# A change to a kernel

A Trainium2 kernel in Tile for eight cores. Each change is traced through the code before it is run; then its result is given, and at the end why.

## The reference

~~~python
import math
import jax, jax.numpy as jnp
from jax import lax
import numpy as np
D_MODEL = 1024
BATCH = 1
SEQ = 2048
DEPTH = 1
N_HEADS = 16
HEAD_DIM = D_MODEL // N_HEADS
N_MIXERS = 2
CHUNK = 64
LEFT_CHUNKS = 8
BAND = (LEFT_CHUNKS + 1) * CHUNK
REL_CLIP = 128
N_REL = (CHUNK - 1) + REL_CLIP + 1
Q_BLOCK = 128
D_FF = int(math.ceil(D_MODEL * 8 / 3 / 256) * 256)
N_A_LAYERS = (DEPTH + N_MIXERS - 1) // N_MIXERS
RMS_EPS = 1e-6
kernel_name = "hybrid_chunkattn_stickbreak_trunk"
def rms_norm(x, g):
    xf = x.astype(jnp.float32)
    y = xf * lax.rsqrt(jnp.mean(xf * xf, axis=-1, keepdims=True) + RMS_EPS)
    return (y * g.astype(jnp.float32)).astype(x.dtype)
def split_heads(h, w_qkv):
    b, s, _ = h.shape
    qkv = (h @ w_qkv).reshape(b, s, 3, N_HEADS, HEAD_DIM)
    qkv = jnp.transpose(qkv, (2, 0, 3, 1, 4))
    return qkv[0], qkv[1], qkv[2]
def merge_heads(o):
    b, h, s, d = o.shape
    return jnp.transpose(o, (0, 2, 1, 3)).reshape(b, s, h * d)
def chunk_relpos_attention(h, w_qkv, w_o, rel_bias):
    b, s, _ = h.shape
    n_chunks = s // CHUNK
    q, k, v = split_heads(h, w_qkv)
    i_idx = np.arange(CHUNK)[:, None]
    j_idx = np.arange(BAND)[None, :]
    rel = np.clip(LEFT_CHUNKS * CHUNK + i_idx - j_idx, -(CHUNK - 1), REL_CLIP) + (CHUNK - 1)
    bias = jnp.take(rel_bias, jnp.asarray(rel, dtype=jnp.int32), axis=1).astype(jnp.float32)
    scale = 1.0 / math.sqrt(HEAD_DIM)
    outs = []
    for c in range(n_chunks):
        k0 = max(0, (c - LEFT_CHUNKS) * CHUNK)
        k1 = (c + 1) * CHUNK
        n_keys = k1 - k0
        q_blk = q[:, :, c * CHUNK:(c + 1) * CHUNK]
        sc = jnp.einsum('bhqd,bhkd->bhqk', q_blk, k[:, :, k0:k1]).astype(jnp.float32) * scale
        sc = sc + bias[None, :, :, BAND - n_keys:]
        p = jax.nn.softmax(sc, axis=-1).astype(v.dtype)
        outs.append(jnp.einsum('bhqk,bhkd->bhqd', p, v[:, :, k0:k1]))
    o = jnp.concatenate(outs, axis=2)
    return merge_heads(o) @ w_o
def stick_breaking_attention(h, w_qkv, w_o):
    b, s, _ = h.shape
    q, k, v = split_heads(h, w_qkv)
    scale = 1.0 / math.sqrt(HEAD_DIM)
    outs = []
    for qb in range(s // Q_BLOCK):
        n_keys = (qb + 1) * Q_BLOCK
        q_blk = q[:, :, qb * Q_BLOCK:(qb + 1) * Q_BLOCK]
        z = jnp.einsum('bhqd,bhkd->bhqk', q_blk, k[:, :, :n_keys]).astype(jnp.float32) * scale
        t_pos = qb * Q_BLOCK + np.arange(Q_BLOCK)
        causal = jnp.asarray((np.arange(n_keys)[None, :] < t_pos[:, None])[None, None])
        log_keep = jnp.where(causal, jax.nn.log_sigmoid(-z), 0.0)
        suffix = lax.cumsum(log_keep, axis=3, reverse=True) - log_keep
        a = jnp.where(causal, jnp.exp(jax.nn.log_sigmoid(z) + suffix), 0.0).astype(v.dtype)
        outs.append(jnp.einsum('bhqk,bhkd->bhqd', a, v[:, :, :n_keys]))
    o = jnp.concatenate(outs, axis=2)
    return merge_heads(o) @ w_o
def swiglu(h, w_gate, w_up, w_down):
    return (jax.nn.silu(h @ w_gate) * (h @ w_up)) @ w_down
def setup_float32(seed: int = 0) -> dict:
    key = jax.random.key(0)
    ks = jax.random.split(key, 12)
    d, f = D_MODEL, D_FF
    nrm = lambda k, shape, fan: jax.random.normal(k, shape, jnp.float32) * (fan ** -0.5)
    gain = lambda k: 1.0 + 0.02 * jax.random.normal(k, (DEPTH, d), jnp.float32)
    return {
        "x": jax.random.normal(ks[0], (BATCH, SEQ, d), jnp.float32),
        "g_pre_mix": gain(ks[1]),
        "g_post_mix": gain(ks[2]),
        "w_qkv": nrm(ks[3], (DEPTH, d, 3 * d), d),
        "w_o": nrm(ks[4], (DEPTH, d, d), d),
        "rel_bias": 0.5 * jax.random.normal(ks[5], (N_A_LAYERS, N_HEADS, N_REL), jnp.float32),
        "g_pre_ffn": gain(ks[6]),
        "g_post_ffn": gain(ks[7]),
        "w_gate": nrm(ks[8], (DEPTH, d, f), d),
        "w_up": nrm(ks[9], (DEPTH, d, f), d),
        "w_down": nrm(ks[10], (DEPTH, f, d), f),
    }
def reference_float32(x, g_pre_mix, g_post_mix, w_qkv, w_o, rel_bias, g_pre_ffn, g_post_ffn, w_gate, w_up, w_down):
    for i in range(DEPTH):
        h = rms_norm(x, g_pre_mix[i])
        if i % N_MIXERS == 0:
            m = chunk_relpos_attention(h, w_qkv[i], w_o[i], rel_bias[i // N_MIXERS])
        else:
            m = stick_breaking_attention(h, w_qkv[i], w_o[i])
        x = x + rms_norm(m, g_post_mix[i])
        h = rms_norm(x, g_pre_ffn[i])
        x = x + rms_norm(swiglu(h, w_gate[i], w_up[i], w_down[i]), g_post_ffn[i])
    return x
_drawn_inputs = setup_float32
def setup_float32(seed=0):
    import zlib
    import numpy as np
    out = dict(_drawn_inputs(seed))
    spreads = {}
    factors = {'g_post_mix': 3.414, 'g_pre_ffn': 3.305, 'g_post_ffn': 4.957}
    for name, (base, spread) in spreads.items():
        noise = np.random.default_rng([zlib.crc32(name.encode()), seed]).standard_normal(out[name].shape)
        drawn = base * np.exp(spread * noise) if base else spread * noise
        out[name] = __import__('jax').numpy.asarray(drawn.astype(out[name].dtype))
    for name, factor in factors.items():
        out[name] = (out[name] * factor).astype(out[name].dtype)
    return out
def setup_inputs():
    return {k: jnp.asarray(v).astype(jnp.bfloat16) for k, v in setup_float32(0).items()}
def reference(**inputs):
    out = reference_float32(**{k: v.astype(jnp.float32) for k, v in inputs.items()})
    return jax.tree.map(lambda v: v.astype(jnp.bfloat16), out)
~~~

## The kernel

This version passes the check below. Lines that stand in the diff are not repeated here, as marked.

~~~python
import numpy as np
import concourse.bass as bass
import concourse.tile as tile
from concourse import mybir
from concourse.libnrt import (
    PhysicalAddress,
    get_dma_mask_from_physical,
    logical_to_physical_core_id,
)
BF = mybir.dt.bfloat16
F32 = mybir.dt.float32
ACT = mybir.ActivationFunctionType
ALU = mybir.AluOpType
EPS = 1e-6
H = 16
FF = 2816
NF = 22
def input_shard_spec():
    return {"x": (None, ("core_a", "core_b", "hbm"), None)}
def _peer(arm, r):
    lg = arm.logical - arm.logical % 8 + r
    me = logical_to_physical_core_id(arm.logical, arm.node_id_4, trn_type="TRN2")
    phys = logical_to_physical_core_id(lg, arm.node_id_4, trn_type="TRN2")
    pa = PhysicalAddress.from_phys(phys)
    return dict(
        pid=pa.pnc,
        routing_id=pa.rid,
        dma_engine_mask=get_dma_mask_from_physical(me, phys),
    )
def _inc(arm, src):
    lg = arm.logical - arm.logical % 8 + src
    me = logical_to_physical_core_id(arm.logical, arm.node_id_4, trn_type="TRN2")
    phys = logical_to_physical_core_id(lg, arm.node_id_4, trn_type="TRN2")
    return bin(get_dma_mask_from_physical(phys, me)).count("1")
def kernel(tc, ins, outs):
    nc = tc.nc
    out = outs[0]
    x_d, wqkv_d, wo_d = ins["x"], ins["w_qkv"], ins["w_o"]
    GROUPS = [list(range(8))]
    POOL, SP = mybir.EngineType.Pool, mybir.EngineType.SP
    from contextlib import ExitStack
    es = ExitStack()
    with es:
        sb = es.enter_context(tc.sbuf_pool(name="sb", bufs=1))
        dr = es.enter_context(
            tc.tile_pool(name="dr", bufs=1, space=bass.MemoryType.DRAM)
        )
        ps = es.enter_context(tc.psum_pool(name="ps", bufs=1))
        def T(name, shape, dtype, offset):
            return sb.tile(shape, dtype, name=name, offset=offset)
        WK, WV, WQ, WO, GA, UP, REST = 0, 16384, 32768, 49152, 65536, 110592, 155648
        cur = [REST]
        def R(name, shape, dtype):
            n = int(np.prod(shape[1:])) * (4 if dtype == F32 else 2)
            o = cur[0]
            cur[0] += (n + 31) // 32 * 32
            t = T(name, shape, dtype, o)
            return t
        wk = T("wk", [128, 8, 1024], BF, WK)
        wv = T("wv", [128, 8, 1024], BF, WV)
        wq = T("wq", [128, 8, 1024], BF, WQ)
        wo = T("wo", [128, 8, 1024], BF, WO)
        x_sb = R("x_sb", [128, 2, 1024], BF)
        act0_off = cur[0]
        cur[0] += 5632
        hT = T("hT", [128, 8, 256], BF, act0_off)
        x2 = [x_sb[:, i, :] for i in range(2)]
        gpm = R("gpm", [128, 1024], BF)
        qbd_off = cur[0]
        qbd = R("qbd", [128, 2, 8, 2, 128], BF)
        kt_own = R("kt_own", [128, 8, 256], BF)
# ... lines 72 to 77 stand in the diff
        gT = R("gT", [128, 16], F32)
        stat = R("stat", [128, 64], F32)
# ... lines 80 to 163 stand in the diff
                    nc.tensor.matmul(
# ... lines 165 to 188 stand in the diff
            else:
# ... lines 190 to 196 stand in the diff
                        rhs=wv[:, k, n * 512 : (n + 1) * 512], start=(k == 0), stop=(k == 7),
                    )
                dst = v_own[:, t, n * 8 : (n + 1) * 8, 0:64]
                src = va[:].rearrange("p (h d) -> p h d", d=64)
                if n:
# ... lines 202 to 217 stand in the diff
            for arm in tc.SwitchCoreId([POOL], n=256):
                rank = arm.logical % 8
                if rank == 7:
                    cc.wait_entry_barrier(synchronizes=[kt_halo[:], v_halo[:]])
                for i, (own, halo) in enumerate(((kt_own, kt_halo), (v_own, v_halo))):
# ... lines 223 to 235 stand in the diff
            return kt_own[:, m, (i - 4) * 128 : (i - 3) * 128]
        def v_tile(i, h):
# ... lines 238 to 352 stand in the diff
            with tc.collective(
                replica_groups=GROUPS, shared_outs=[recv[rt][:]], sems=1, alternate_barrier_sems=True
            ) as cc:
                for arm in tc.SwitchCoreId([POOL, SP], n=256):
                    rank = arm.logical % 8
                    if rank:
                        cc.remote_dma(
                            recv[rt][:, rank - 1, :], oo[rt][:], remote_sem=cc.sems[0], **_peer(arm, 0)
                        )
                    else:
                        nc.sync.dma_start(out=out_v[:, 0, rt, :], in_=oo[rt][:])
                        inc = sum(_inc(arm, s) for s in range(1, 8))
# ... lines 365 to 395 stand in the diff
~~~

## The check

Each version is built for the chip and then run in the instruction-level simulator with its race detector on. The run must end, and the outputs must be finite and agree with the reference within bounds. A version can fail by a data race, a semaphore race, a deadlock, NaN or inf, wrong values, a read of memory that it has not written, or a refusal by the build. The simulator fills memory that was never written with NaN and refuses most reads of bytes that still belong to an earlier tile. Tile gives a tile its slot at its first write; tiles of one tag take their slots in the order in which the code first writes them, while other ready work may be reordered; a deadlock over slots is found when the kernel is built. The race detector takes semaphore waits and drains, with what follows from them, as order. Queue order serves between TensorE's matmuls and transposes, except in the row-tile case below; on another engine it does not order a compute instruction's write after an earlier compute instruction's read, whatever the distance. It also counts as data races, when nothing orders them, two engines on one PSUM bank and 32-partition quadrant, reads included; two matmuls from different row tiles of one tiling mode into one bank and quadrant; and two Pool instructions in which different Q7 cores both read or both write the same 16 partitions, the cores being counted from each operand's start partition. A wait on an engine's compute instruction covers its earlier compute instructions. Most reads of SBUF or PSUM bytes last written under another tensor's name are refused, padding included.

## Change 1, to the kernel above

~~~diff
--- before.py
+++ after.py
@@ -72,6 +72,7 @@
         kt_halo = R("kt_halo", [128, 2, 8, 256], BF)
         v_own = R("v_own", [128, 2, H, 65], BF)
         v_halo = R("v_halo", [128, 2, 2, H, 65], BF)
+        eb_off = cur[0]
         eb = R("eb", [128, H, 2, 128], BF)
         ident = R("ident", [128, 128], BF)
         anti = R("anti", [128, 128], BF)
@@ -80,84 +81,80 @@
         eps_t = R("eps_t", [128, 1], F32)
         mhalf = R("mhalf", [128, 1], F32)
         assert cur[0] <= 212800, cur[0]
+        def after(inst, *others):
+            for o in others:
+                tc.add_manual_dep(
+                    inst.ins, o.ins.name,
+                    mybir.DependencyInfo(mybir.DependencyClass.Sync, mybir.DependencyReason.DATA),
+                    reason="bound the loads in flight",
+                )
+        stream = []
+        def load(dst, src, ahead=3):
+            d = nc.sync.dma_start(out=dst, in_=src)
+            if len(stream) >= ahead:
+                after(d, stream[-ahead])
+            stream.append(d)
+        rb = T("rb", [H, 192], BF, GA)
+        ext = T("ext", [H, 384], BF, GA + 512)
+        nb = T("nb", [H, 1], F32, GA + 2048)
+        graw = T("graw", [16, 128], BF, GA + 4096)
         x_v = x_d[0].rearrange("(t p) c -> p t c", p=128)
+        wqkv_v = wqkv_d[0].rearrange("(k p) c -> p k c", p=128)
         nc.sync.dma_start(out=x_sb[:, 0, :], in_=x_v[:, 0, :])
         nc.scalar.dma_start(out=x_sb[:, 1, :], in_=x_v[:, 1, :])
-        wqkv_v = wqkv_d[0].rearrange("(k p) c -> p k c", p=128)
-        for w, c0 in ((wk, 1024), (wv, 2048), (wq, 0)):
-            for k0 in (0, 4):
-                nc.sync.dma_start(
-                    out=w[:, k0 : k0 + 4, :],
-                    in_=wqkv_v[:, k0 : k0 + 4, c0 : c0 + 1024],
-                )
-        wo_v = wo_d[0].rearrange("(k p) c -> p k c", p=128)
-        nc.sync.dma_start(out=wo[:], in_=wo_v)
+        for k0 in (0, 4):
+            nc.sync.dma_start(out=wk[:, k0 : k0 + 4, :], in_=wqkv_v[:, k0 : k0 + 4, 1024:2048])
+        nc.gpsimd.dma_start(out=rb[:], in_=ins["rel_bias"][0])
+        nc.gpsimd.dma_start(
+            out=graw[0:8, :], in_=ins["g_pre_mix"][0].rearrange("(a b) -> a b", b=128)
+        )
+        nc.gpsimd.dma_start(
+            out=graw[8:16, :], in_=ins["g_pre_ffn"][0].rearrange("(a b) -> a b", b=128)
+        )
+        nc.vector.memset(mhalf[:], -0.5)
+        nc.gpsimd.memset(anti[:], 0.0)
+        nc.gpsimd.affine_select(
+            out=anti[:], in_=anti[:], compare_op=ALU.not_equal, fill=1.0, base=-127,
+            pattern=[[1, 128]], channel_multiplier=1,
+        )
         nc.gpsimd.memset(ident[:], 0.0)
         nc.gpsimd.affine_select(
             out=ident[:], in_=ident[:], compare_op=ALU.not_equal, fill=1.0, base=0,
             pattern=[[-1, 128]], channel_multiplier=1,
         )
-        nc.gpsimd.memset(anti[:], 0.0)
-        nc.gpsimd.affine_select(
-            out=anti[:], in_=anti[:], compare_op=ALU.not_equal, fill=1.0, base=-127,
-            pattern=[[1, 128]], channel_multiplier=1,
-        )
-        nc.vector.memset(eps_t[:], EPS)
-        nc.vector.memset(mhalf[:], -0.5)
-        rb = T("rb", [H, 192], BF, GA)
-        ext = T("ext", [H, 384], BF, GA + 512)
-        nb = T("nb", [H, 1], F32, GA + 2048)
-        nc.scalar.dma_start(out=rb[:], in_=ins["rel_bias"][0])
-        nc.gpsimd.memset(ext[:], 1.0)
-        nc.vector.tensor_scalar(nb[:], rb[:, 191:192], -1.0, None, ALU.mult)
-        nc.scalar.activation(ext[:, 64:256], rb[:], ACT.Exp, bias=nb[:], scale=1.0)
-        nc.vector.tensor_copy(ext[:, 0:64], ext[:, 64:65].to_broadcast([H, 64]))
-        ext_d = dr.tile([H, 384], BF, name="ext_d")
-        nc.scalar.dma_start(out=ext_d[:], in_=ext[:])
-        graw = T("graw", [16, 128], BF, GA + 4096)
-        nc.scalar.dma_start(
-            out=graw[0:8, :], in_=ins["g_pre_mix"][0].rearrange("(a b) -> a b", b=128)
-        )
-        nc.scalar.dma_start(
-            out=graw[8:16, :], in_=ins["g_pre_ffn"][0].rearrange("(a b) -> a b", b=128)
-        )
-        exd = ext_d[:]
-        for h in range(H):
-            nc.scalar.dma_start(
-                out=eb[:, h, :, :],
-                in_=bass.AP(exd.tensor, exd.offset + h * 384, [[1, 128], [128, 2], [1, 128]]),
-            )
-        nc.scalar.dma_start(out=gpm[:], in_=ins["g_post_mix"][0].partition_broadcast(128))
-        nc.gpsimd.memset(kt_halo[:], 0.0)
-        nc.gpsimd.memset(v_halo[:], 0.0)
-        nc.gpsimd.memset(v_own[:, :, :, 64:65], 1.0)
-        nc.gpsimd.memset(qbd[:], 0.0)
+        nc.vector.memset(kt_halo[:], 0.0)
+        nc.vector.memset(v_halo[:], 0.0)
         nstat = [0]
         def st_col():
             c = nstat[0]
             nstat[0] += 1
             return stat[:, c : c + 1]
-        def rstd_of(parts):
-            r = st_col()
-            s = parts[0]
-            if len(parts) > 1:
-                s2 = st_col()
-                nc.gpsimd.tensor_tensor(s2, parts[0], parts[1], ALU.add)
-                s = s2
-            e = st_col()
-            nc.gpsimd.tensor_tensor(e, s, eps_t[:], ALU.add)
+        def rstd_of(last, first=None):
+            r, e = st_col(), st_col()
+            if first is None:
+                nc.gpsimd.tensor_scalar(e, last, EPS, None, ALU.add)
+            else:
+                f = st_col()
+                nc.gpsimd.tensor_scalar(f, first, EPS, None, ALU.add)
+                nc.gpsimd.tensor_tensor(e, last, f, ALU.add)
             nc.gpsimd.tensor_tensor(r, e, mhalf[:], ALU.pow)
             return r
-        junk = T("junk", [128, 1024], BF, UP)
-        xn = [T(f"xn{t}", [128, 1024], BF, UP + 2048 * (1 + t)) for t in range(2)]
-        gps = ps.tile([128, 512], F32, name="gps", tag="acc", bufs=4)
+        xn = [T(f"xn{t}", [128, 1024], BF, UP + 2048 * t) for t in range(2)]
+        rs = []
+        for t in range(2):
+            ms = st_col()
+            if t == 0:
+                nc.scalar.activation(xn[t][:], x_sb[:, t, :], ACT.Square, scale=1.0 / 32, accum_out=ms)
+            else:
+                nc.vector.scalar_tensor_tensor(
+                    xn[t][:], x_sb[:, t, :], 1.0 / 1024, x_sb[:, t, :], ALU.mult, ALU.mult, accum_out=ms
+                )
+            rs.append(rstd_of(ms))
+        gps = ps.tile([128, 512], F32, name="gps", tag="o", bufs=2)
         nc.tensor.matmul(gps[:, 0:16], lhsT=graw[:], rhs=ident[0:16, 0:16], start=True, stop=True)
         nc.vector.tensor_copy(gT[:], gps[:, 0:16])
         for t in range(2):
-            ms = st_col()
-            nc.scalar.activation(junk[:], x_sb[:, t, :], ACT.Square, scale=1.0 / 32, accum_out=ms)
-            r = rstd_of([ms])
-            nc.vector.tensor_scalar(xn[t][:], x_sb[:, t, :], r, None, ALU.mult)
+            nc.vector.tensor_scalar(xn[t][:], x_sb[:, t, :], rs[t], None, ALU.mult)
             for k0 in (0, 4):
                 tp = ps.tile([128, 4, 128], F32, name="tp", tag="st", bufs=3)
                 for k in range(4):
@@ -165,24 +162,52 @@
                         tp[:, k, :], lhsT=xn[t][:, (k0 + k) * 128 : (k0 + k + 1) * 128],
                         rhs=anti[:], start=True, stop=True,
                     )
-                nc.vector.tensor_tensor(
-                    hT[:, k0 : k0 + 4, t * 128 : (t + 1) * 128], tp[:],
-                    gT[:, k0 : k0 + 4].unsqueeze(2).to_broadcast([128, 4, 128]), ALU.mult,
-                )
+                if k0:
+                    for k in range(4):
+                        nc.scalar.activation(
+                            hT[:, 4 + k, t * 128 : (t + 1) * 128], tp[:, k], ACT.Copy,
+                            scale=gT[:, 4 + k : 5 + k],
+                        )
+                else:
+                    nc.vector.tensor_tensor(
+                        hT[:, k0 : k0 + 4, t * 128 : (t + 1) * 128], tp[:],
+                        gT[:, k0 : k0 + 4].unsqueeze(2).to_broadcast([128, 4, 128]), ALU.mult,
+                    )
+        nc.gpsimd.memset(ext[:], 1.0)
+        nc.vector.tensor_scalar(nb[:], rb[:, 191:192], -1.0, None, ALU.mult)
+        nc.scalar.activation(ext[:, 64:256], rb[:], ACT.Exp, bias=nb[:], scale=1.0)
+        nc.vector.tensor_copy(ext[:, 0:64], ext[:, 64:65].to_broadcast([H, 64]))
+        for w, c0 in ((wv, 2048), (wq, 0)):
+            for k0 in (0, 4):
+                load(w[:, k0 : k0 + 4, :], wqkv_v[:, k0 : k0 + 4, c0 : c0 + 1024], 9)
+        ext_d = dr.tile([H, 384], BF, name="ext_d")
+        nc.gpsimd.dma_start(out=ext_d[:], in_=ext[:])
+        exd = ext_d[:]
+        load(eb[:], bass.AP(exd.tensor, exd.offset, [[1, 128], [384, H], [1, 256]]))
+        nc.gpsimd.memset(eb[0:64, :, 0, 0:64], 0.0)
+        nc.vector.memset(qbd[:], 0.0)
+        nc.gpsimd.memset(v_own[:, :, :, 64:65], 1.0)
         wg = T("wg", [128, 8, FF], BF, GA)
         wu = T("wu", [128, 8, FF], BF, UP)
+        wo_v = wo_d[0].rearrange("(k p) c -> p k c", p=128)
+        for k0 in (0, 4):
+            load(wo[:, k0 : k0 + 4], wo_v[:, k0 : k0 + 4])
+        load(gpm[:], ins["g_post_mix"][0].partition_broadcast(128))
         g_v = ins["w_gate"][0].rearrange("(k p) c -> p k c", p=128)
         u_v = ins["w_up"][0].rearrange("(k p) c -> p k c", p=128)
-        for c0 in range(0, FF, 704):
-            nc.sync.dma_start(out=wg[:, :, c0 : c0 + 704], in_=g_v[:, :, c0 : c0 + 704])
-            nc.sync.dma_start(out=wu[:, :, c0 : c0 + 704], in_=u_v[:, :, c0 : c0 + 704])
-        kacc = [ps.tile([128, 2, 256], F32, name="kacc", tag="acc", bufs=4) for _ in range(4)]
-        for dt in range(8):
-            for k in range(8):
-                nc.tensor.matmul(
-                    kacc[dt // 2][:, dt % 2, :], lhsT=wk[:, k, dt * 128 : (dt + 1) * 128],
-                    rhs=hT[:, k, :], start=(k == 0), stop=(k == 7),
-                )
+        for c0 in range(0, FF, 352):
+            load(wg[:, :, c0 : c0 + 352], g_v[:, :, c0 : c0 + 352])
+            load(wu[:, :, c0 : c0 + 352], u_v[:, :, c0 : c0 + 352])
+        kacc = [
+            ps.tile([128, 2, 256], F32, name="kacc", tag="acc" if j < 3 else "st", bufs=3) for j in range(4)
+        ]
+        for k0 in (0, 4):
+            for dt in range(8):
+                for k in range(k0, k0 + 4):
+                    nc.tensor.matmul(
+                        kacc[dt // 2][:, dt % 2, :], lhsT=wk[:, k, dt * 128 : (dt + 1) * 128],
+                        rhs=hT[:, k, :], start=(k == 0 and dt % 2 == 0), stop=(k == 7), skip_group_check=True,
+                    )
         for j in range(4):
             if j % 2:
                 nc.scalar.copy(kt_own[:, 2 * j : 2 * j + 2, :], kacc[j][:])
@@ -190,7 +215,7 @@
                 nc.vector.tensor_copy(kt_own[:, 2 * j : 2 * j + 2, :], kacc[j][:])
         for t in range(2):
             for n in range(2):
-                va = ps.tile([128, 512], F32, name="va", tag="acc", bufs=4)
+                va = ps.tile([128, 512], F32, name="va", tag="acc", bufs=3)
                 for k in range(8):
                     nc.tensor.matmul(
                         va[:], lhsT=hT[:, k, t * 128 : (t + 1) * 128],
@@ -202,16 +227,6 @@
                     nc.scalar.copy(dst, src)
                 else:
                     nc.vector.tensor_copy(dst, src)
-        for m in range(8):
-            qa = ps.tile([128, 512], F32, name="qa", tag="acc", bufs=4)
-            for k in range(8):
-                nc.tensor.matmul(
-                    qa[:, 0:256], lhsT=wq[:, k, m * 128 : (m + 1) * 128], rhs=hT[:, k, :],
-                    start=(k == 0), stop=(k == 7),
-                )
-            qv = qa[:, 0:256].rearrange("p (t q) -> p t q", q=128)[:, :, ::-1]
-            nc.vector.tensor_scalar(qbd[0:64, :, m, 0, :], qv[0:64], 0.125, None, ALU.mult)
-            nc.scalar.mul(qbd[64:128, :, m, 1, :], qv[64:128], 0.125)
         with tc.collective(
             replica_groups=GROUPS, shared_outs=[kt_halo[:], v_halo[:]], sems=2, alternate_barrier_sems=True
         ) as cc:
@@ -223,13 +238,28 @@
                     for d in (1, 2):
                         if rank + d < 8:
                             cc.remote_dma(
-                                halo[:, 2 - d],
-                                own[:], remote_sem=cc.sems[i], **_peer(arm, rank + d),
+                                halo[:, 2 - d], own[:], remote_sem=cc.sems[i], **_peer(arm, rank + d),
                             )
                 for i, halo in enumerate((kt_halo, v_halo)):
                     inc = sum(_inc(arm, rank - d) for d in (1, 2) if rank - d >= 0)
                     if inc:
-                        cc.wait_inc(cc.sems[i], inc, acquire=[halo[:]])
+                        cc.wait_inc(cc.sems[i], inc, acquire=[halo[:]], expected_ns=7000)
+        PB = [T(f"P{j}", [128, 5, 2, 128], BF, WK + 2560 * j) for j in range(4)]
+        On = T("On", [128, 1024], BF, WK + 10240)
+        OT = T("OT", [128, 8, 128], BF, WK + 12288)
+        mg = T("mg", [128, 1024], BF, WK + 14336)
+        linv = [R(f"linv{i}", [128, H], F32) for i in range(2)]
+        th = [R(f"th{j}", [128, 2, 128], F32) for j in range(2)]
+        def q_proj(m):
+            qa = ps.tile([128, 512], F32, name="qa", tag="acc", bufs=3)
+            for k in range(8):
+                nc.tensor.matmul(
+                    qa[:, 0:256], lhsT=wq[:, k, m * 128 : (m + 1) * 128], rhs=hT[:, k, :],
+                    start=(k == 0), stop=(k == 7),
+                )
+            qv = qa[:, 0:256].rearrange("p (t q) -> p t q", q=128)[:, :, ::-1]
+            nc.vector.tensor_scalar(qbd[0:64, :, m, 0, :], qv[0:64], 0.125, None, ALU.mult)
+            nc.vector.tensor_scalar(qbd[64:128, :, m, 1, :], qv[64:128], 0.125, None, ALU.mult)
         def kt_tile(i, m):
             if i < 4:
                 return kt_halo[:, i // 2, m, (i % 2) * 128 : (i % 2 + 1) * 128]
@@ -238,115 +268,110 @@
             if i < 4:
                 return v_halo[:, i // 2, i % 2, h, :]
             return v_own[:, i - 4, h, :]
-        PB = [T(f"P{j}", [128, 5, 2, 128], BF, WK + 2560 * j) for j in range(3)]
-        On = T("On", [128, 1024], BF, WK + 7680)
-        OT = T("OT", [128, 8, 128], BF, WK + 9728)
-        mg = T("mg", [128, 1024], BF, WK + 11776)
-        junk2 = T("junk2", [128, 1024], BF, WK + 13824)
-        h2 = T("h2", [128, 1024], BF, WQ + 12288)
-        h2T = [T(f"h2T{i}", [128, 8, 128], BF, WQ + 14336 if i == 0 else WQ + 12288) for i in range(2)]
-        linv = [R(f"linv{i}", [128, H], F32) for i in range(2)]
-        def attention(qt):
-            for m in range(8):
-                P = PB[m % 3]
-                for lo, n in ((3, 2), (1, 2), (0, 1)):
-                    s = ps.tile([128, 2, 2, 128], F32, name="s", tag="st", bufs=3)
-                    for j in range(n):
-                        nc.tensor.matmul(
-                            s[:, j], lhsT=kt_tile(qt + lo + j, m), rhs=qbd[:, qt, m],
-                            start=True, stop=True,
-                        )
-                    nc.scalar.activation(P[:, lo : lo + n], s[:, 0:n], ACT.Exp)
-                ebv = eb[:, 2 * m : 2 * m + 2, ::-1, :].rearrange("p h t q -> p t h q")
-                nc.vector.tensor_tensor(P[:, 3:5], P[:, 3:5], ebv, ALU.mult)
-                nc.gpsimd.memset(P[0:64, 4, :, 0:64], 0.0)
-                nc.gpsimd.memset(P[64:128, 0, :, 64:128], 0.0)
-                if m % 2 == 0:
-                    o = ps.tile([128, 4, 65], F32, name="o", tag="o", bufs=1)
-                for a in range(2):
-                    for t in range(5):
-                        nc.tensor.matmul(
-                            o[:, 2 * (m % 2) + a, :], lhsT=P[:, t, a, :], rhs=v_tile(qt + t, 2 * m + a),
-                            start=(t == 0), stop=(t == 4),
-                        )
-                if m % 2:
-                    g = m // 2
-                    lv = linv[qt][:, 4 * g : 4 * g + 4]
-                    nc.vector.reciprocal(lv, o[:, :, 64:65].rearrange("p h o -> p (h o)"))
-                    nc.vector.tensor_tensor(
-                        On[:, g * 256 : (g + 1) * 256].rearrange("p (h d) -> p h d", d=64),
-                        o[:, :, 0:64], lv.unsqueeze(2).to_broadcast([128, 4, 64]), ALU.mult,
-                    )
+        npb = [0]
+        pbuf = {}
+        def scores(qt, m):
+            P = pbuf[qt, m] = PB[npb[0] % 4]
+            npb[0] += 1
+            for lo, n in ((3, 2), (1, 2), (0, 1)):
+                s = ps.tile([128, 2, 2, 128], F32, name="s", tag="st", bufs=3)
+                for j in range(n):
+                    nc.tensor.matmul(
+                        s[:, j], lhsT=kt_tile(qt + lo + j, m), rhs=qbd[:, qt, m], start=True, stop=True,
+                    )
+                nc.scalar.activation(P[:, lo : lo + n], s[:, 0:n], ACT.Exp)
+            ebv = eb[:, 2 * m : 2 * m + 2, ::-1, :].rearrange("p h t q -> p t h q")
+            nc.vector.tensor_tensor(P[:, 3:5], P[:, 3:5], ebv, ALU.mult)
+            nc.gpsimd.memset(P[64:128, 0, :, 64:128], 0.0)
+        ops = {}
+        def pv(qt, m):
+            P = pbuf[qt, m]
+            if m % 2 == 0:
+                ops[qt] = ps.tile([128, 4, 65], F32, name="o", tag="o", bufs=2)
+            o = ops[qt]
+            for a in range(2):
+                for i, t in enumerate((3, 4, 1, 2, 0)):
+                    nc.tensor.matmul(
+                        o[:, 2 * (m % 2) + a, :], lhsT=P[:, t, a, :], rhs=v_tile(qt + t, 2 * m + a),
+                        start=(i == 0), stop=(i == 4),
+                    )
+            if m % 2:
+                g = m // 2
+                lv = linv[qt][:, 4 * g : 4 * g + 4]
+                nc.vector.reciprocal(lv, o[:, :, 64:65].rearrange("p h o -> p (h o)"))
+                nc.vector.tensor_tensor(
+                    On[:, g * 256 : (g + 1) * 256].rearrange("p (h d) -> p h d", d=64),
+                    o[:, :, 0:64], lv.unsqueeze(2).to_broadcast([128, 4, 64]), ALU.mult,
+                )
         def out_proj(qt):
-            tp = ps.tile([128, 8, 128], BF, name="tpo", tag="st", bufs=3)
-            for k in range(8):
-                nc.tensor.transpose(tp[:, k, :], On[:, k * 128 : (k + 1) * 128], ident[:])
-            nc.vector.tensor_copy(OT[:, 0:4], tp[:, 0:4])
-            nc.scalar.copy(OT[:, 4:8], tp[:, 4:8])
+            for half in range(2):
+                tp = ps.tile([128, 4, 128], BF, name="tpo", tag="acc", bufs=3)
+                for k in range(4):
+                    nc.tensor.transpose(tp[:, k, :], On[:, (4 * half + k) * 128 : (4 * half + k + 1) * 128], ident[:])
+                nc.vector.tensor_copy(OT[:, 4 * half : 4 * half + 4], tp[:])
             parts = []
             for n in range(2):
-                ma = ps.tile([128, 512], F32, name="ma", tag="acc", bufs=4)
+                ma = ps.tile([128, 512], F32, name="ma", tag="acc", bufs=3)
                 for k in range(8):
                     nc.tensor.matmul(
                         ma[:], lhsT=OT[:, k, :], rhs=wo[:, k, n * 512 : (n + 1) * 512],
                         start=(k == 0), stop=(k == 7),
                     )
                 c = st_col()
-                nc.scalar.activation(junk2[:, n * 512 : (n + 1) * 512], ma[:], ACT.Square, scale=1.0 / 32, accum_out=c)
-                nc.vector.tensor_tensor(
-                    mg[:, n * 512 : (n + 1) * 512], ma[:], gpm[:, n * 512 : (n + 1) * 512], ALU.mult
-                )
+                sl = slice(n * 512, (n + 1) * 512)
+                nc.scalar.activation(h2[:, sl], ma[:], ACT.Square, scale=1.0 / 32, accum_out=c)
+                nc.vector.tensor_tensor(mg[:, sl], ma[:], gpm[:, sl], ALU.mult)
                 parts.append(c)
-            r = rstd_of(parts)
+            r = rstd_of(parts[1], parts[0])
             nc.vector.scalar_tensor_tensor(x2[qt], mg[:], r, x_sb[:, qt, :], ALU.mult, ALU.add)
             c = st_col()
-            nc.scalar.activation(junk2[:], x2[qt], ACT.Square, scale=1.0 / 32, accum_out=c)
-            r2 = rstd_of([c])
+            nc.scalar.activation(h2[:], x2[qt], ACT.Square, scale=1.0 / 32, accum_out=c)
+            r2 = rstd_of(c)
             nc.vector.tensor_scalar(h2[:], x2[qt], r2, None, ALU.mult)
-            tp2 = ps.tile([128, 8, 128], BF, name="tp2", tag="st", bufs=3)
-            for k in range(8):
-                nc.tensor.transpose(tp2[:, k, :], h2[:, k * 128 : (k + 1) * 128], ident[:])
-            nc.vector.tensor_tensor(
-                h2T[qt][:], tp2[:], gT[:, 8:16].unsqueeze(2).to_broadcast([128, 8, 128]), ALU.mult
+        def ffn_in(qt):
+            for half in range(2):
+                tp2 = ps.tile([128, 4, 128], BF, name="tp2", tag="acc", bufs=3)
+                for k in range(4):
+                    nc.tensor.transpose(tp2[:, k, :], h2[:, (4 * half + k) * 128 : (4 * half + k + 1) * 128], ident[:])
+                nc.vector.tensor_tensor(
+                    h2T[qt][:, 4 * half : 4 * half + 4], tp2[:],
+                    gT[:, 8 + 4 * half : 12 + 4 * half].unsqueeze(2).to_broadcast([128, 4, 128]), ALU.mult,
+                )
+        nth = [0]
+        def ffn_up(rt, j):
+            a = ps.tile([128, 2, 2, 128], F32, name="gu", tag="acc", bufs=3)
+            for gi, w in enumerate((wg, wu)):
+                for c in range(2):
+                    f = 2 * j + c
+                    for k in range(8):
+                        nc.tensor.matmul(
+                            a[:, gi, c, :], lhsT=w[:, k, f * 128 : (f + 1) * 128], rhs=h2T[rt][:, k, :],
+                            start=(k == 0), stop=(k == 7),
+                        )
+            t = th[nth[0] % 2]
+            nth[0] += 1
+            nc.scalar.activation(t[:], a[:, 0], ACT.Tanh, scale=0.5)
+            nc.vector.scalar_tensor_tensor(t[:], t[:], 1.0, a[:, 0], ALU.add, ALU.mult)
+            nc.vector.scalar_tensor_tensor(
+                act[rt][:, 2 * j : 2 * j + 2, :], t[:], 0.5, a[:, 1], ALU.mult, ALU.mult
             )
-        act = [None, None]
-        act[0] = T("act0", [128, NF, 128], BF, act0_off)
-        th = [R(f"th{j}", [128, 2, 128], F32) for j in range(2)]
-        def ffn_up(rt):
-            for j in range(NF // 2):
-                a = ps.tile([128, 2, 2, 128], F32, name="gu", tag="acc", bufs=4)
-                for gi, w in enumerate((wg, wu)):
-                    for c in range(2):
-                        f = 2 * j + c
-                        for k in range(8):
-                            nc.tensor.matmul(
-                                a[:, gi, c, :], lhsT=w[:, k, f * 128 : (f + 1) * 128], rhs=h2T[rt][:, k, :],
-                                start=(k == 0), stop=(k == 7),
-                            )
-                tht = tut = th[j % 2]
-                nc.scalar.activation(tht[:], a[:, 0], ACT.Tanh, scale=0.5)
-                nc.vector.scalar_tensor_tensor(tut[:], tht[:], 1.0, a[:, 0], ALU.add, ALU.mult)
-                nc.vector.scalar_tensor_tensor(
-                    act[rt][:, 2 * j : 2 * j + 2, :], tut[:], 0.5, a[:, 1], ALU.mult, ALU.mult
-                )
+        def wdt(f):
+            return (wd_k[:, f] if f < 8 else wd_v[:, f - 8] if f < 16 else wd_q[:, f - 16])
         def ffn_down(rt):
             order = list(range(8, NF)) + list(range(8))
-            ya = [ps.tile([128, 512], F32, name="ya", tag="acc", bufs=4) for _ in range(2)]
-            for i, f in enumerate(order):
-                for n in range(2):
-                    nc.tensor.matmul(
-                        ya[n][:], lhsT=act[rt][:, f, :], rhs=wd[f][:, n * 512 : (n + 1) * 512],
-                        start=(i == 0), stop=(i == NF - 1),
-                    )
             parts = []
             for n in range(2):
+                sl = slice(n * 512, (n + 1) * 512)
+                ya = ps.tile([128, 512], F32, name="ya", tag="acc", bufs=3)
+                for i, f in enumerate(order):
+                    nc.tensor.matmul(
+                        ya[:], lhsT=act[rt][:, f, :], rhs=wdt(f)[:, sl], start=(i == 0), stop=(i == NF - 1),
+                    )
                 c = st_col()
-                nc.scalar.activation(junk3[:, n * 512 : (n + 1) * 512], ya[n][:], ACT.Square, scale=1.0 / 32, accum_out=c)
-                nc.vector.tensor_tensor(
-                    yg[:, n * 512 : (n + 1) * 512], ya[n][:], gpf[:, n * 512 : (n + 1) * 512], ALU.mult
-                )
+                nc.scalar.activation(junk3[:, sl], ya[:], ACT.Square, scale=1.0 / 32, accum_out=c)
+                nc.vector.tensor_tensor(yg[:, sl], ya[:], gpf[:, sl], ALU.mult)
                 parts.append(c)
-            r = rstd_of(parts)
+            r = rstd_of(parts[1], parts[0])
             nc.vector.scalar_tensor_tensor(oo[rt][:], yg[:], r, x2[rt], ALU.mult, ALU.add)
         def gather(rt):
             out_v = out[0].rearrange("(r t p) c -> p r t c", t=2, p=128)
@@ -365,31 +390,60 @@
                         cc.wait_entry_barrier(synchronizes=[recv[rt][:]])
                         cc.wait_inc(cc.sems[0], inc, acquire=[recv[rt][:]])
                         nc.sync.dma_start(out=out_v[:, 1:8, rt, :], in_=recv[rt][:])
-        attention(0)
+        for m in range(8):
+            q_proj(m)
+            scores(0, m)
+            if m >= 2:
+                pv(0, m - 2)
+        wd_v = T("wd_v", [128, 8, 1024], BF, WV)
+        wd_q = T("wd_q", [128, 6, 1024], BF, WQ)
+        d_v = ins["w_down"][0].rearrange("(f p) c -> p f c", p=128)
+        for f in range(0, 8, 2):
+            load(wd_v[:, f : f + 2], d_v[:, 8 + f : 10 + f])
+        for f in range(0, 6, 2):
+            load(wd_q[:, f : f + 2], d_v[:, 16 + f : 18 + f])
+        h2 = T("h2", [128, 1024], BF, WQ + 12288)
+        h2T = [T("h2T0", [128, 8, 128], BF, WQ + 14336), None]
+        act = [T("act0", [128, NF, 128], BF, act0_off), None]
+        scores(1, 0)
+        pv(0, 6)
+        scores(1, 1)
+        pv(0, 7)
+        scores(1, 2)
         out_proj(0)
-        attention(1)
-        act[1] = T("act1", [128, NF, 128], BF, qbd_off)
+        pv(1, 0)
+        scores(1, 3)
+        pv(1, 1)
+        scores(1, 4)
+        ffn_in(0)
+        ju = 0
+        for m in range(2, 8):
+            if m < 5:
+                scores(1, m + 3)
+            ffn_up(0, ju)
+            ju += 1
+            pv(1, m)
+        out_proj(1)
+        h2T[1] = T("h2T1", [128, 8, 128], BF, eb_off + 5632)
+        for j in range(ju, 9):
+            ffn_up(0, j)
+        ffn_in(1)
+        wd_k = T("wd_k", [128, 8, 1024], BF, WK)
+        for f in range(0, 8, 2):
+            load(wd_k[:, f : f + 2], d_v[:, f : f + 2])
+        act[1] = T("act1", [128, NF, 128], BF, eb_off)
         gpf = T("gpf", [128, 1024], BF, qbd_off + 5632)
+        load(gpf[:], ins["g_post_ffn"][0].partition_broadcast(128))
         oo = [T(f"oo{i}", [128, 1024], BF, qbd_off + 7680 + 2048 * i) for i in range(2)]
         yg = T("yg", [128, 1024], BF, qbd_off + 11776)
         junk3 = T("junk3", [128, 1024], BF, qbd_off + 13824)
-        recv = [None, None]
-        wd = [None] * NF
-        d_v = ins["w_down"][0].rearrange("(f p) c -> p f c", p=128)
-        for f in range(8, NF):
-            wd[f] = T(f"wd{f}", [128, 1024], BF, 2048 * f)
-        for f in range(8, NF):
-            nc.sync.dma_start(out=wd[f][:], in_=d_v[:, f, :])
-        nc.scalar.dma_start(out=gpf[:], in_=ins["g_post_ffn"][0].partition_broadcast(128))
-        ffn_up(0)
-        out_proj(1)
-        for f in range(8):
-            wd[f] = T(f"wd{f}", [128, 1024], BF, 2048 * f)
-            nc.sync.dma_start(out=wd[f][:], in_=d_v[:, f, :])
-        recv[0] = T("recv0", [128, 7, 1024], BF, WO)
+        recv = [T("recv0", [128, 7, 1024], BF, WO), None]
+        ffn_up(0, 9)
+        ffn_up(0, 10)
+        for j in range(NF // 2):
+            ffn_up(1, j)
         ffn_down(0)
         gather(0)
-        ffn_up(1)
+        recv[1] = T("recv1", [128, 7, 1024], BF, GA)
         ffn_down(1)
-        recv[1] = T("recv1", [128, 7, 1024], BF, GA)
         gather(1)
~~~

### Trace

1. Hunks in order.
   - `eb_off` names eb's offset.
   - Prologue: new `after`/`load` pacing, loads moved between queues, memsets moved between Pool and Vector, `rstd_of` rewritten, `junk` dropped, t=1's square sum moved to Vector, `gps` moved to tag "o" (bufs 2).
   - hT evacuation is split between ACT and DVE. eb becomes one DMA with a zeroed block. wo/wg/wu go through `load`. `kacc` is spread over "acc" (3) and "st" (3), with one `start` per bank.
   - `va` uses bufs=3. The q projection moves after the halo collective into `q_proj`, and `wait_inc` gains `expected_ns`.
   - Attention is split into `scores`/`pv` with four P buffers. out_proj, ffn_in, ffn_up and ffn_down are re-cut.
   - Final schedule: new interleave, wd_k/wd_v/wd_q, and h2T1/act1 over eb.

2. PSUM banks: "acc" 3 + "st" 3 + "o" 2 = 8. The largest tiles ([128,512] F32, [128,2,2,128] F32, [128,2,256] F32, [128,4,128] F32) take 2048 bytes, one bank each. The count is exactly eight.

3. Does the `kacc` flag change lose sums? `start=(k == 0 and dt % 2 == 0)`: dt=0,k=0 clears the whole bank's bits and overwrites its 256 columns. dt=1,k=0 has no start, finds clear bits on columns 256..511 and overwrites. In the second pass k=4..7 accumulates on set bits for both. dt=7,k=0 lands in kacc[3] after dt=6's start. The Trainium skill's PSUM page allows this idiom: first_mm only on the first matmul in the bank, with disjoint columns. Two matmuls into one tile's bank keep queue order. The sums are right.

4. Can tag slots deadlock? Four tp tiles rotate through "st", then kacc[3], then the s tiles. Each tp is freed by its hT evacuation, which needs only `gps` and tp. The three acc kaccs and kacc[3] are freed by copies needing no later tile. ma's two tiles, gu, and ya taken one at a time are each freed by ACT/DVE readers that need no later acc tile. The "o" tiles run gps, then one per pair of m. (0,6) is finished by pv(0,7) before pv(1,0). No cycle appears.

5. P buffer rotation. scores(0,0..7) take PB 0,1,2,3,0,1,2,3. At m=4, PB[0] is rewritten, and its reader pv(0,0) was coded at m=2. scores(1,0) takes PB[0] (held (0,4), read at m=6). scores(1,1) takes PB[1] after pv(0,5). scores(1,2) takes PB[2] after pv(0,6). scores(1,3) takes PB[3] after pv(0,7). scores(1,4) takes PB[0] after pv(1,0). The loop's scores(1,5), (1,6), (1,7) follow pv(1,1), pv(1,2), pv(1,3). Every rewrite stands after its reader in code, so Tile records it as a wait on that read.

6. In `pv` the order is (3,4,1,2,0) with start at i=0. Could a=1's start clear a=0's bits while a=0's t=0 awaits the Pool memset? Both write the same tile and bank, and TensorE queue order holds within it, so a=0's last matmul comes first.

7. Mask: the removed `memset(P[0:64, 4, :, 0:64], 0.0)` is replaced by `memset(eb[0:64, :, 0, 0:64], 0.0)`. `ebv` reverses t, so P tile 4 is multiplied by eb t=0 and tile 3 by t=1. The block P[0:64,4,·,0:64] is therefore multiplied by zero, and exp is finite. The other memset, P[64:128,0], remains.

8. eb DMA: old element p + 128t + q of row h, new `[[1, 128], [384, H], [1, 256]]` gives p + j with j = 128t+q. The last index in a row is 127+255 = 382 < 384. The source overlaps itself, which is legal for a source. The destination is four-dimensional [128,16,2,128] against [128,16,256]; element counts agree at 4096 per partition. The Trainium skill does not say whether a builder wants equal shapes; this remains a small refusal risk.

9. SBUF overlays:
   - P: 4×2560 = 10240; On to 12288; OT to 14336; mg to 16384. Exactly wk.
   - wd_v: 16384 over wv, whose last readers are the va matmuls.
   - wd_q: 12288 over wq; h2 to 14336, h2T0 to 16384. All eight q_proj calls precede them.
   - act0 5632 over hT, last read in q_proj(7).
   - act1 5632 and h2T1 to 7680 within eb's 8192; eb is last read in scores(1,7).
   - gpf, oo, yg, junk3 at qbd_off+5632..15872, over qbd, kt_own and part of kt_halo, last read by scores(1,7).
   - wd_k is loaded after out_proj(1), the last use of On, OT and mg. recv0 lies over wo, recv1 over wg after ffn_up(1).

   Each new tile's first write follows the old readers in code.

10. Space, in bytes: 155648 + x_sb 4096 + act0 5632 + gpm 2048 + qbd 8192 + kt_own 4096 + kt_halo 8192 + v_own 4160 + v_halo 8320 + eb 8192 + ident and anti 512 + gT 64 + stat 256 + eps_t and mhalf 64 = 209472. linv 128 and th 2048 give 211648, under 212800 and unchanged in total. `eps_t` now has neither writer nor reader, so no unwritten read arises.

11. `rstd_of`: one part gives last+EPS; two give last+(first+EPS). mhalf is still set. stat columns: 6 + 2×8 + 2×5 = 32 of 64. For t=1, x·(1/1024)·x with `accum_out=ms` must sum; ACT's (x/32)² sums likewise. That the Vector form adds along the row, rather than folding by the second operator, is not stated; it is the least certain value in the version.

12. hT's ACT half: `ACT.Copy` with `scale=gT[:, 4 + k : 5 + k]`, a [128,1] F32 operand. The Trainium skill lists scale as an immediate or a per-partition pointer for ACTIVATE. Shapes [128,128] agree. ACT alone reads the k0=4 tile, DVE alone the k0=0 tile, so no bank is shared.

13. Halo: the memsets on Vector precede the collective, whose `shared_outs` name both tiles. v_own's ones and data are written before the sends. For rank 0, halo values and their ones column stay zero, so absent keys add nothing. The arm lines left out are not guessed at.

14. `load` pacing: each DMA waits on one already in `stream`, so edges only go backwards. eb waits on ext_d, which waits on ext; wg's first write waits for rb, ext, nb and graw, all read earlier in code. wu waits for xn. No load waits on a later one, and the new wd_k loads stand after their releases.

15. h2: out_proj(0) writes, ffn_in(0) reads, out_proj(1) rewrites after it. On: pv(1,1) rewrites group 0 after out_proj(0). ffn_up(0) runs j = 0..5 in the loop, 6..8, then 9 and 10: eleven, complete. `wdt` maps f<8, 8..15, 16..21 to the w_down rows loaded. Pool's P memsets always start at partition 64 and the one eb memset at 0, so these memsets do not put different Q7 cores on the same 16 partitions.

16. Weighing: no certain fault was found. The riskiest new access is kacc's shared bank with one start, closed by `start=(k == 0 and dt % 2 == 0)` and code order. Residual doubts are the accumulate on Vector and the eb DMA shape. The forecast is a pass.

Verdict before the run: it passes the check (chance of passing: 82 in 100).

### Result

The version passed the check.

## Why change 1 passed

A near version gave wrong values:

~~~text
AssertionError: relative error 5.502404e-01 > 2e-2
assert 0.5502404148949758 < 0.02
~~~

From that version to this one:

~~~diff
--- before.py
+++ after.py
@@ -207,5 +207,5 @@
                     nc.tensor.matmul(
                         kacc[dt // 2][:, dt % 2, :], lhsT=wk[:, k, dt * 128 : (dt + 1) * 128],
-                        rhs=hT[:, k, :], start=(k == 0), stop=(k == 7), skip_group_check=True,
+                        rhs=hT[:, k, :], start=(k == 0 and dt % 2 == 0), stop=(k == 7), skip_group_check=True,
                     )
         for j in range(4):
~~~

The easiest place to break was the rewritten K projection. It now runs `for k0 in (0, 4):` outside `for dt in range(8):`, so the two groups of one `kacc` tile are both open at once. Each tile is 2×256 F32, 2048 bytes, one bank.

The rule comes from the Trainium skill's PSUM page: a first matmul clears the written bits of its whole bank in the quadrants it writes, not the data, and a later matmul without it overwrites wherever the bit is clear. `start=(k == 0 and dt % 2 == 0)` gives each bank one clear. The odd dt's k=0 then finds its columns clear and overwrites them, and both halves add k=4..7 in the second pass.

The near version differs only in `start=(k == 0)`. There the odd dt's start clears the even half after its k=0..3. The even half's k=4 then overwrites, so half of the contraction is lost for dt 0, 2, 4 and 6. K is finite but wrong, which fits `relative error 5.502404e-01 > 2e-2`. The message names no tile, but that line is the only difference.

The earlier kernel used `start=(k == 0)` safely because each dt ran all eight k before the next dt started. A chip run was not run.

The trace in hindsight. The forecast was right. Step 3 decided it: it followed the single start per bank, the odd half's overwrite on clear bits and the second pass. Step 14 is false where it says "each DMA waits on one already in `stream`": the four wv and wq loads pass ahead=9 while the stream holds 0 to 3 entries, so they add no such wait. Its finding that no load waits on a later one stands. The pass settles, for the checker, step 8's doubt on the eb DMA's shape and step 11's on the Vector `accum_out` sum. Step 13 is false where it speaks of "arm lines left out": every arm line stands in the kernel listing or in the diff.

To carry over. When a matmul loop is reordered so that two accumulation groups sharing a PSUM bank and quadrant are open together, as here with `skip_group_check=True` and no memset of the region to 0 beforehand, check that only the first matmul issued there carries the start flag and that the groups use disjoint columns.
